# Layer-1 input projection: an eighth rotating slot for the weight-term buffers, with reworked slot indexing, reuse waits and prefetch distance

A Trainium2 kernel in raw Bass, reviewed for correctness before it was run.

## The reference

~~~python
import jax, jax.numpy as jnp
from jax import lax
import numpy as np
D_MODEL = 1024
BATCH = 1
SEQ = 2048
DEPTH = 2
DEC_BATCH = 8
DEC_SEQ = 16
PAST_LEN = 128
CHUNK = 64
N_PAST_CHUNKS = 8
PAST_BAND = N_PAST_CHUNKS * CHUNK
BAND = (N_PAST_CHUNKS + 1) * CHUNK
MIX_WIDTH = 3 * D_MODEL // 4
X_WIDTH = D_MODEL // 4
D_INNER = MIX_WIDTH + X_WIDTH
HD_A = 64
H_A = MIX_WIDTH // HD_A
REL_CLIP = 128
DK_B = 128
DV_B = 128
H_B = MIX_WIDTH // DK_B
H_X = 4
HD_X = X_WIDTH // H_X
N_MEM = 256
N_MIXERS = 2
N_A = (DEPTH + 1) // 2
N_B = DEPTH // 2
D_PROJ = 3 * MIX_WIDTH + X_WIDTH + D_INNER
EPS = 1e-6
NEG = -1e30
F32 = jnp.float32
kernel_name = 'hybrid_streaming_encoder_step'
def rmsnorm(x, g):
    x32 = x.astype(F32)
    y = x32 * lax.rsqrt(jnp.mean(x32 * x32, axis=-1, keepdims=True) + EPS)
    return (y * g.astype(F32)).astype(x.dtype)
def heads(t, h, d):
    return t.reshape(*t.shape[:-1], h, d)
def rel_bias_lookup(table, dist):
    idx = jnp.clip(dist, -REL_CLIP, REL_CLIP) + REL_CLIP
    return table[:, idx].astype(F32)
def band_attn_prompt(q, k, v, table):
    b, t = q.shape[:2]
    nc = t // CHUNK
    qc = q.reshape(b, nc, CHUNK, H_A, HD_A)
    pad = ((0, 0), (N_PAST_CHUNKS, 0), (0, 0), (0, 0), (0, 0))
    kp = jnp.pad(k.reshape(b, nc, CHUNK, H_A, HD_A), pad)
    vp = jnp.pad(v.reshape(b, nc, CHUNK, H_A, HD_A), pad)
    kb = jnp.concatenate([kp[:, j:j + nc] for j in range(N_PAST_CHUNKS + 1)], axis=2)
    vb = jnp.concatenate([vp[:, j:j + nc] for j in range(N_PAST_CHUNKS + 1)], axis=2)
    s = jnp.einsum('bcqhd,bckhd->bchqk', qc, kb).astype(F32) * (HD_A ** -0.5)
    dist = PAST_BAND + jnp.arange(CHUNK)[:, None] - jnp.arange(BAND)[None, :]
    s = s + rel_bias_lookup(table, dist)
    valid = (jnp.arange(BAND) // CHUNK)[None, :] >= (N_PAST_CHUNKS - jnp.arange(nc))[:, None]
    s = jnp.where(valid[None, :, None, None, :], s, NEG)
    p = jax.nn.softmax(s, axis=-1).astype(v.dtype)
    o = jnp.einsum('bchqk,bckhd->bcqhd', p, vb)
    return o.reshape(b, t, MIX_WIDTH)
def band_attn_sample(q, k, v, k_cache, v_cache, table):
    b, s_len = q.shape[:2]
    L = k_cache.shape[1]
    kk = jnp.concatenate([k_cache.astype(k.dtype), k], axis=1)
    vv = jnp.concatenate([v_cache.astype(v.dtype), v], axis=1)
    s = jnp.einsum('bqhd,bkhd->bhqk', q, kk).astype(F32) * (HD_A ** -0.5)
    dist = L + jnp.arange(s_len)[:, None] - jnp.arange(L + s_len)[None, :]
    s = s + rel_bias_lookup(table, dist)
    p = jax.nn.softmax(s, axis=-1).astype(v.dtype)
    o = jnp.einsum('bhqk,bkhd->bqhd', p, vv)
    return o.reshape(b, s_len, MIX_WIDTH)
def hgrn2_inputs(a, b, c, lb):
    q = heads(a, H_B, DK_B).astype(F32)
    z = heads(b, H_B, DK_B).astype(F32)
    i = heads(c, H_B, DV_B).astype(F32)
    lbh = lb.reshape(H_B, DK_B)
    log_f = jnp.logaddexp(jnp.log(lbh), jnp.log1p(-lbh) + jax.nn.log_sigmoid(z))
    k = (1.0 - lbh) * jax.nn.sigmoid(-z)
    return q, k, i, log_f
def hgrn2_block(S, q, k, i, log_f):
    t = q.shape[1]
    A = jnp.cumsum(log_f, axis=1)
    causal = jnp.tril(jnp.ones((t, t), dtype=bool))
    diff = A[:, :, None] - A[:, None, :]
    decay = jnp.exp(jnp.where(causal[None, :, :, None, None], diff, -jnp.inf))
    attn = jnp.einsum('bthk,btshk,bshk->bhts', q, decay, k)
    o = jnp.einsum('bhts,bshv->bthv', attn, i) + jnp.einsum('bthk,bhkv->bthv', q * jnp.exp(A), S)
    a_last = A[:, -1]
    S_new = jnp.exp(a_last)[..., None] * S + jnp.einsum('bshk,bshv->bhkv', k * jnp.exp(a_last[:, None] - A), i)
    return S_new, o
def hgrn2_prompt(q, k, i, log_f):
    b, t = q.shape[:2]
    nb = t // CHUNK
    def to_blocks(u):
        return u.reshape(b, nb, CHUNK, *u.shape[2:]).swapaxes(0, 1)
    S0 = jnp.zeros((b, H_B, DK_B, DV_B), F32)
    S, o = lax.scan(lambda S, xs: hgrn2_block(S, *xs), S0,
                    (to_blocks(q), to_blocks(k), to_blocks(i), to_blocks(log_f)))
    return S, o.swapaxes(0, 1).reshape(b, t, H_B, DV_B)
def hgrn2_out(o, g, dtype):
    o = rmsnorm(o, g.reshape(H_B, DV_B))
    return o.reshape(*o.shape[:-2], MIX_WIDTH).astype(dtype)
def mem_kv(mem, g, w):
    kv = rmsnorm(mem, g) @ w
    return heads(kv[..., :X_WIDTH], H_X, HD_X), heads(kv[..., X_WIDTH:], H_X, HD_X)
def cross_attn(q, mk, mv):
    s = jnp.einsum('bthd,bmhd->bhtm', q, mk.astype(q.dtype)).astype(F32) * (HD_X ** -0.5)
    p = jax.nn.softmax(s, axis=-1).astype(q.dtype)
    o = jnp.einsum('bhtm,bmhd->bthd', p, mv.astype(q.dtype))
    return o.reshape(*o.shape[:-2], X_WIDTH)
def in_proj(x, g, w):
    p = rmsnorm(x, g) @ w
    m = MIX_WIDTH
    return (p[..., :m], p[..., m:2 * m], p[..., 2 * m:3 * m],
            heads(p[..., 3 * m:3 * m + X_WIDTH], H_X, HD_X), p[..., 3 * m + X_WIDTH:])
def out_proj(x, mix_o, xq, mk, mv, gate, w):
    y = jnp.concatenate([mix_o, cross_attn(xq, mk, mv)], axis=-1) * jax.nn.silu(gate)
    return x + y @ w
def setup_inputs(seed: int = 0) -> dict:
    key = jax.random.key(seed)
    ks = jax.random.split(key, 18)
    band_len = min(PAST_BAND, PAST_LEN)
    def nrm(k, shape, s=1.0):
        return s * jax.random.normal(k, shape, F32)
    return {
        'x_prompt': nrm(ks[0], (BATCH, SEQ, D_MODEL)),
        'x_sample': nrm(ks[1], (DEC_BATCH, DEC_SEQ, D_MODEL)),
        'cache_a_k': nrm(ks[2], (N_A, DEC_BATCH, band_len, H_A, HD_A)),
        'cache_a_v': nrm(ks[3], (N_A, DEC_BATCH, band_len, H_A, HD_A)),
        'state_b': nrm(ks[4], (N_B, DEC_BATCH, H_B, DK_B, DV_B), 0.3),
        'cache_mem_k': nrm(ks[5], (DEPTH, DEC_BATCH, N_MEM, H_X, HD_X)),
        'cache_mem_v': nrm(ks[6], (DEPTH, DEC_BATCH, N_MEM, H_X, HD_X)),
        'mem_prompt': nrm(ks[7], (BATCH, N_MEM, D_MODEL)),
        'ln_g': 1.0 + nrm(ks[8], (DEPTH, D_MODEL), 0.02),
        'w_in': nrm(ks[9], (DEPTH, D_MODEL, D_PROJ), D_MODEL ** -0.5),
        'w_out': nrm(ks[10], (DEPTH, D_INNER, D_MODEL), D_INNER ** -0.5),
        'rel_bias_table': nrm(ks[11], (N_A, H_A, 2 * REL_CLIP + 1), 0.5),
        'lower_bounds': nrm(ks[12], (N_B, MIX_WIDTH)),
        'hgrn_norm_g': 1.0 + nrm(ks[13], (N_B, MIX_WIDTH), 0.02),
        'mem_norm_g': 1.0 + nrm(ks[14], (DEPTH, D_MODEL), 0.02),
        'w_mem_kv': nrm(ks[15], (DEPTH, D_MODEL, 2 * X_WIDTH), D_MODEL ** -0.5),
        'final_g': 1.0 + nrm(ks[16], (D_MODEL,), 0.02),
    }
def reference(x_prompt, x_sample, cache_a_k, cache_a_v, state_b, cache_mem_k, cache_mem_v, mem_prompt,
              ln_g, w_in, w_out, rel_bias_table, lower_bounds, hgrn_norm_g, mem_norm_g, w_mem_kv, final_g):
    lb_all = jnp.cumsum(jax.nn.softmax(lower_bounds.astype(F32), axis=0), axis=0)
    lb_all = lb_all - lb_all[:1]
    xp, xs = x_prompt, x_sample
    ak_p, av_p, sb_p, mk_pl, mv_pl, ak_s, av_s, sb_s = [], [], [], [], [], [], [], []
    for l in range(DEPTH):
        j = l // N_MIXERS
        mk_p, mv_p = mem_kv(mem_prompt, mem_norm_g[l], w_mem_kv[l])
        a_p, b_p, c_p, xq_p, g_p = in_proj(xp, ln_g[l], w_in[l])
        a_s, b_s, c_s, xq_s, g_s = in_proj(xs, ln_g[l], w_in[l])
        if l % N_MIXERS == 0:
            k_p, v_p = heads(b_p, H_A, HD_A), heads(c_p, H_A, HD_A)
            o_p = band_attn_prompt(heads(a_p, H_A, HD_A), k_p, v_p, rel_bias_table[j])
            k_s, v_s = heads(b_s, H_A, HD_A), heads(c_s, H_A, HD_A)
            o_s = band_attn_sample(heads(a_s, H_A, HD_A), k_s, v_s, cache_a_k[j], cache_a_v[j], rel_bias_table[j])
            keep = min(PAST_BAND, k_p.shape[1])
            ak_p.append(k_p[:, -keep:])
            av_p.append(v_p[:, -keep:])
            ak_s.append(k_s)
            av_s.append(v_s)
        else:
            S_p, o = hgrn2_prompt(*hgrn2_inputs(a_p, b_p, c_p, lb_all[j]))
            o_p = hgrn2_out(o, hgrn_norm_g[j], xp.dtype)
            S_s, o = hgrn2_block(state_b[j].astype(F32), *hgrn2_inputs(a_s, b_s, c_s, lb_all[j]))
            o_s = hgrn2_out(o, hgrn_norm_g[j], xs.dtype)
            sb_p.append(S_p.astype(xp.dtype))
            sb_s.append(S_s.astype(state_b.dtype))
        xp = out_proj(xp, o_p, xq_p, mk_p, mv_p, g_p, w_out[l])
        xs = out_proj(xs, o_s, xq_s, cache_mem_k[l], cache_mem_v[l], g_s, w_out[l])
        mk_pl.append(mk_p)
        mv_pl.append(mv_p)
    y_prompt = rmsnorm(xp, final_g)
    y_sample = rmsnorm(xs, final_g)
    return (y_prompt, y_sample, jnp.stack(ak_p), jnp.stack(av_p), jnp.stack(sb_p), jnp.stack(mk_pl), jnp.stack(mv_pl),
            jnp.stack(ak_s), jnp.stack(av_s), jnp.stack(sb_s))
_drawn_inputs = setup_inputs
def setup_inputs(seed=0):
    import zlib
    import numpy as np
    out = dict(_drawn_inputs(seed))
    spreads = {}
    factors = {'hgrn_norm_g': 6.024, 'mem_norm_g': 2.773, 'final_g': 2.858}
    for name, (base, spread) in spreads.items():
        noise = np.random.default_rng([zlib.crc32(name.encode()), seed]).standard_normal(out[name].shape)
        drawn = base * np.exp(spread * noise) if base else spread * noise
        out[name] = __import__('jax').numpy.asarray(drawn.astype(out[name].dtype))
    for name, factor in factors.items():
        out[name] = (out[name] * factor).astype(out[name].dtype)
    return out
~~~

## The kernel before

This version passed the check below.

Parts that the change does not touch are left out, as marked.

~~~python
from contextlib import ExitStack
import concourse.bass as bass
from concourse import mybir
F32 = mybir.dt.float32
F32R = mybir.dt.float32r
U32 = mybir.dt.uint32
ALU = mybir.AluOpType
ACT = mybir.ActivationFunctionType
AX_X = mybir.AxisListType.X
P = 128
D = 1024
KD = D // P
SEQ = 2048
NT = SEQ // P
TS = NT
NTOK = SEQ + P
SB, SL = 8, 16
MIX = 768
MG = MIX // P
HA, HD = 12, 64
HX = 4
NMEM = 256
XW = HX * HD
NG = (3 * MIX + XW + D) // P
CHUNK = 64
BAND = 640
CLIP = 128
EPS = 1e-6
DEPTH = 2
BIG = 1e30
GQ, GK, GV, GX, GG = 0, MG, 2 * MG, 3 * MG, 3 * MG + 2
HALF, SHALF = 2 * P, P // 2
PASSES, TERMS, WPAIRS = NT // 4, 7, NG // 2
STEPS = TERMS * WPAIRS
ORDER = [0, 1, 2] + list(range(GG // 2, NG // 2)) + list(range(3, GG // 2))
def place(step):
    p, r = divmod(step, STEPS)
    c, j = divmod(r, TERMS)
    return p, c, j
def column(q):
    p, c = divmod(q, WPAIRS)
    return WPAIRS - 1 - c if p % 2 else c
def kept(step):
    p, c, _ = place(step)
    return p > 0 and c == 0
def made(step):
    return step + 1 - TERMS * place(step)[0]
def scale_of(c, l):
    g = 2 * ORDER[c]
    return -HD ** -0.5 if GX <= g < GG or g < GK and l == 0 else 1.0
BLOCKS = [(0, 512), (512, 512), (1024, 384), (1408, 384), (1792, 384)]
NBLK = len(BLOCKS)
def wait(eng, sem, value):
    if not (isinstance(value, int) and value <= 0):
        eng.wait_ge(sem, value)
def counted(eng, value):
    return value if isinstance(value, int) else eng.to_reg(value)
# ... lines 58 to 70 left out
class Semaphores:
# ... lines 72 to 75 left out
    def __call__(self, name):
        self.held.append(self.ctx.enter_context(self.nc.semaphore(name)))
        return self.held[-1]
    def software(self, name):
        return self._software.enter_context(self.nc.semaphore(name))
# ... lines 81 to 112 left out
class Early:
    COUNT, TILES = 5, [TS, 0, 1, 2, 3]
# ... lines 115 to 144 left out
class Opening:
    RING = 5
    SWIDE = 2 * P + P
# ... lines 148 to 177 left out
    def load(self, sp, v, l, n):
# ... lines 179 to 184 left out
        for at, to, src, done in ((0, self.raw[0], part(mk, 0, 0), self.s_raw[0]), (1, self.raw[1], part(mk, 0, 1), self.s_raw[0]),
# ... lines 186 to 194 left out
            if n == at:
                sp.dma_start(to, src).then_inc(done, 16)
class Sample:
    STEPS = 4
# ... lines 199 to 245 left out
class Halves:
    SLOTS = TERMS + 2
    SUMS = {0: ((0, 0), (1, 1), ALU.add), 2: ((1, 0), (0, 0), ALU.subtract), 4: ((0, 1), (1, 1), ALU.subtract),
            5: ((0, 0), (0, 1), ALU.add), 6: ((1, 0), (1, 1), ALU.add)}
    PLAIN = {1: (0, 0), 3: (1, 1)}
    def __init__(self, nc, sem, l):
        self.nc, self.l = nc, l
        self.sum, self.hi, self.lo = {}, {}, {}
        self.s_raw, self.s_hi, self.s_lo, self.s_add = (sem(f"x{l}_{n}") for n in ("raw", "hi", "lo", "add"))
    def slot(self, i, sb, shadowed):
        n, l = HALF + (SHALF if i < TERMS else 0), self.l
        self.hi[i] = sb(f"x{l}_hi{i}", [P, 4, n], F32R)
# ... lines 258 to 268 left out
    def width(p):
        return HALF + (SHALF if p == 0 else 0)
    def of(self, store, p, j):
        whole = store[(TERMS * p + j) % self.SLOTS][:]
        return whole if whole.shape[2] == self.width(p) else whole.rearrange("p k n -> p (k n)")[:, 0:4 * HALF].rearrange("p (k n) -> p k n", n=HALF)
    def source(self, p, j):
        if p == 0:
            return self.raw0[self.PLAIN[j]][:] if j in self.PLAIN else self.of(self.sum, p, j)
        return self.of(self.sum, p, j) if j == 0 else {1: self.raw[0, 0], 2: self.raw[1, 0], 3: self.raw[1, 1],
                                                       4: self.raw[0, 1], 5: self.raw[0, 0], 6: self.spare}[j]
    MADE = {0: {0: 1, 2: 2, 4: 3, 5: 4, 6: 5}, 1: {0: 1, 6: 2, 2: 3, 5: 4, 4: 5}}
    def add(self, nc, dve, p, j):
        a, b, op = self.SUMS[j]
        raw = self.raw if p else self.raw0
        if p:
            dve.wait_ge(self.s_add, 5 * p + self.MADE[1][j] - 1)
            if j == 5:
                dve.wait_ge(self.s_lo, TERMS * p + 2)
        nc.vector.tensor_tensor(self.source(p, j), raw[a][:], raw[b][:], op).then_inc(self.s_add, 1)
    def high(self, nc, act, p, j):
        if j in self.SUMS:
            act.wait_ge(self.s_add, 5 * p + self.MADE[min(p, 1)][j])
        nc.scalar.copy(self.of(self.hi, p, j), self.source(p, j)).then_inc(self.s_hi, 1)
    def low(self, nc, dve, p, j):
        dve.wait_ge(self.s_hi, TERMS * p + j + 1)
        nc.vector.tensor_tensor(self.of(self.lo, p, j), self.source(p, j), self.of(self.hi, p, j).bitcast(F32),
                                ALU.subtract).then_inc(self.s_lo, 1)
class Terms:
    SUMS = {0: ((0, 0), (1, 1), ALU.add), 1: ((1, 0), (1, 1), ALU.add), 3: ((0, 0), (0, 1), ALU.add),
            5: ((1, 0), (0, 0), ALU.subtract), 6: ((0, 1), (1, 1), ALU.subtract)}
    PLAIN = {2: (1, 1), 4: (0, 0)}
    ON_DVE, ON_POOL = (0, 1, 3), (5, 6)
    def __init__(self, sem, l, w_in, tsum):
        self.l, self.tsum = l, tsum
        self.whole = 2 * TERMS * l
        self.pairs = w_in[l].rearrange("(k p) (c n) -> c p k n", p=P, n=2 * P)
        self.raw, self.first = [], []
        self.hi, self.lo, self.sum = {}, {}, {}
        self.s_w = [sem.software(f"pj{l}_w{i}") for i in range(2)]
        self.s_dve, self.s_pool, self.s_hi, self.s_lo, self.s_mm, self.s_free = (
            sem(f"pj{l}_{n}") for n in ("wdve", "wpool", "wh", "wl", "mm", "free"))
        self.s_tst = {j: sem(f"pj{l}_tst{j}") for j in range(TERMS)}
        self.s_tld = [sem(f"pj{l}_tld{j}") for j in range(TERMS)]
    def raws(self, buf, ahead):
        self.raw.append(buf)
        self.first.append(ahead)
        ahead.loads = [(buf[:], self.pairs[ORDER[len(self.raw) - 1]])]
    def term(self, j, sb, shadowed):
        l = self.l
        self.hi[j] = sb(f"pj{l}_wh{j}", [P, 4, P], F32R)
        with ExitStack() as shadow:
            self.sum[j] = shadowed(shadow)(f"pj{l}_wt{j}", [P, 4, P])
        self.lo[j] = sb(f"pj{l}_wl{j}", [P, 4, P], F32R)
    def raw_of(self, c, at):
        r, k = at
        return self.raw[c % 2][:, 4 * k:4 * k + 4, r * P:(r + 1) * P]
    def source(self, step):
        p, c, j = place(step)
        return self.raw_of(c, self.PLAIN[j]) if p == 0 and j in self.PLAIN else self.sum[j][:]
    def loaded(self, eng, c):
        if c < 2:
            self.first[c].wait(eng)
        else:
            eng.wait_ge(self.s_w[c % 2], 16 * (c // 2))
    def summed(self, eng, c, j):
        if j in self.ON_DVE:
            eng.wait_ge(self.s_dve, len(self.ON_DVE) * c + self.ON_DVE.index(j) + 1)
        else:
            eng.wait_ge(self.s_pool, len(self.ON_POOL) * c + self.ON_POOL.index(j) + 1)
    def freed(self, eng, step):
        old = step - TERMS
        if 0 <= old < self.whole:
            eng.wait_ge(self.s_mm, old + 1)
        elif old >= 0:
            eng.wait_ge(self.s_free, old + 1 - self.whole)
    def add(self, nc, eng, step):
        _, c, j = place(step)
        a, b, op = self.SUMS[j]
        self.loaded(eng, c)
        self.freed(eng, step)
        if TERMS <= step < self.whole + TERMS:
            eng.wait_ge(self.s_tst[j], 16 * c)
        on, done = (nc.vector, self.s_dve) if j in self.ON_DVE else (nc.gpsimd, self.s_pool)
        on.tensor_tensor(self.sum[j][:], self.raw_of(c, a), self.raw_of(c, b), op).then_inc(done, 1)
    def keep(self, sp, step):
        _, c, j = place(step)
        if j in self.PLAIN:
            self.loaded(sp, c)
            if TERMS <= step < self.whole + TERMS:
                sp.wait_ge(self.s_tst[j], 16 * c)
        else:
            self.summed(sp, c, j)
        sp.dma_start(self.tsum[c, j], self.source(step)).then_inc(self.s_tst[j], 16)
    def fetch(self, sp, step):
        p, _, j = place(step)
        c = column(step // TERMS)
        self.freed(sp, step)
        if p == 1 or p == 2 and c == WPAIRS - 1:
            sp.wait_ge(self.s_tst[j], 16 * (c + 1))
        sp.dma_start(self.sum[j][:], self.tsum[c, j]).then_inc(self.s_tld[j], 16)
    def high(self, nc, act, step):
        p, c, j = place(step)
        wait(act, self.s_mm, step - TERMS + 1)
        if p > 0:
            act.wait_ge(self.s_tld[j], 16 * ((p - 1) * (WPAIRS - 1) + c))
        elif j in self.PLAIN:
            self.loaded(act, c)
        else:
            self.summed(act, c, j)
        nc.scalar.mul(self.hi[j][:], self.source(step), scale_of(column(step // TERMS), self.l)).then_inc(self.s_hi, 1)
    def low(self, nc, dve, step):
        p, c, j = place(step)
        dve.wait_ge(self.s_hi, made(step) - self.whole)
        if p == 0 and j in self.SUMS:
            dve.wait_ge(self.s_tst[j], 16 * (c + 1))
        nc.vector.scalar_tensor_tensor(out=self.lo[j][:], in0=self.source(step), scalar=scale_of(column(step // TERMS), self.l),
                                       in1=self.hi[j][:].bitcast(F32), op0=ALU.mult, op1=ALU.subtract).then_inc(self.s_lo, 1)
class Room:
    WIDE = 2 * (HALF + SHALF)
    def outs(self, l, sb):
        self.out = [sb(f"pj{l}_out{i}", [P, 2, self.WIDE]) for i in range(2)]
        self.sig = sb(f"pj{l}_sig", [P, 2, self.WIDE])
    def more(self, l, sb):
        self.out.append(sb(f"pj{l}_out2", [P, 2, self.WIDE]))
        self.sig2 = [self.sig, sb(f"pj{l}_sig2", [P, 2, self.WIDE])]
    def sums(self, l, sb):
# ... lines 395 to 402 left out
def hybrid_encoder(nc, x_prompt, x_sample, cache_a_k, cache_a_v, state_b, cache_mem_k, cache_mem_v, mem_prompt,
# ... lines 404 to 407 left out
    with top, nc.allow_non_contiguous_dma(reason="channel vectors onto partitions, and the small bias table"):
        def dram(name, shape):
            return nc.dram_tensor(name, shape, F32, kind="Internal").ap()
        def sb_in(ctx):
            return lambda name, shape, dt=F32: ctx.enter_context(nc.sbuf_tensor(name, shape, dt))
        def sb_far_in(ctx):
            return lambda name, shape, dt=F32: ctx.enter_context(nc.sbuf_tensor(name, shape, dt, side="right"))
        def ps_in(ctx):
            return lambda name, shape, dt=F32: ctx.enter_context(nc.psum_tensor(name, shape, dt))
# ... lines 417 to 463 left out
        with Semaphores(nc, software) as sem3, ExitStack() as memory:
            with ExitStack() as outer:
                with Semaphores(nc, software) as sem1:
# ... lines 467 to 473 left out
                    with ExitStack() as ctx:
                        sb1, far1 = sb_in(ctx), sb_far_in(ctx)
                        x = Halves(nc, sem1, 1)
                        w = Terms(sem1, 1, w_in, tsum)
                        room = Room()
                        for i in (8, 7):
                            x.slot(i, far1, sb_far_in)
                        nat1 = far1("pj1_nat1", [P, D])
                        far1("pj1_wraw0_held", [P, KD, 2 * P])
# ... lines 483 to 488 left out
                        room.outs(1, sb1)
                        sb1("pj1_pad0", [P, 256])
                        x.slot(3, sb1, sb_in)
                        sb1("pj1_shift0", [P, 16])
                        w.term(0, sb1, sb_in)
                        sb1("pj1_pad1", [P, 496])
                        for i in (1, 2, 0, 4, 5, 6):
                            x.slot(i, sb1, sb_in)
                        sb1("pj1_shift1", [P, 16])
                        for j in range(1, TERMS):
                            w.term(j, sb1, sb_in)
                        room.sums(1, sb1)
                        room.more(1, sb1)
                        project(nc, 1, sem1, ps_in, locals(), x, w, lambda t: x_mid[t], proj, None, room, early, samp, None)
                woh = sb_in(memory)("woh1", [P, KD, D], F32R)
                with ExitStack() as shadow:
                    wor = sb_in(shadow)("wor1", [P, KD, D])
                wol = sb_in(memory)("wol1", [P, KD, D], F32R)
                o_s = sb_far_in(memory)("o_s1", [P, D])
# ... lines 508 to 510 left out
def begin(nc, sem, sb_in, ps_in, v, x, w, x_of, keep):
# ... lines 512 to 514 left out
    RING, PIECES, PER = 5, 8, 2
    order = ["m0", "m1", TS, 0, 1, 2, 3]
    S_ALL = len(order)
    s_in = [sem(f"bg_in{i}") for i in range(S_ALL)]
    HELD = [0, 1, 2, 3, 0, 1, 0, 1]
# ... lines 520 to 527 left out
    def mem_before(s):
        return sum(is_mem(i) for i in range(s))
    def mem_rows(s):
        return int(order[s][1])
    LAST = S_ALL - 1
# ... lines 533 to 538 left out
    with ExitStack() as ctx:
# ... lines 540 to 548 left out
        TP = [[ps(f"bg_tp{i}{h}", [P, 512]) for h in range(2)] for i in range(2)]
        KV = [ps(f"bg_kv{i}", [P, 512]) for i in range(4)]
        with nc.Block() as block:
# ... lines 552 to 659 left out
            def _(dve):
# ... lines 661 to 683 left out
                dve.wait_ge(s_gt, 1)
                nc.vector.tensor_tensor(lbd[:], lbraw[:], lbraw[:], ALU.subtract).then_inc(s_lbx, 1)
                for s in range(S_ALL):
                    if s + 2 < S_ALL:
# ... lines 688 to 778 left out
def project(nc, l, sem, ps_in, v, x, w, x_of, proj, keep, room, early, samp, opening):
    ident, g_ln, neg_half = v["ident"], v["g_ln"], v["neg_half"]
    ALL, TILES = PASSES * STEPS, 4 * (PASSES - 1)
# ... lines 782 to 788 left out
    TURNS = [(0, 0), (1, 0), (2, 0), (0, 1), (3, 1), (4, 1), (3, 0), (4, 0), (1, 1), (2, 1)]
    ON_ACT = [(2, 0), (4, 1), (4, 0), (2, 1)]
    LOWS = {5: 1, 6: 3, 8: 0, 10: 2, 12: 4, 13: 5, 14: 6}
    if l:
        x.evacuated = 8
    RAWS, TURNED = x.evacuated, len(TURNS) * l
# ... lines 795 to 802 left out
    COUNT = {plain: 0, gate: 1, forget: 2}
# ... lines 804 to 809 left out
    def rank(q):
        return sum(each(i) > 0 for i in range(q))
    def older(q):
        return max([i for i in range(q) if each(i)], default=0)
    def gates_stored(q, b):
        return 16 * sum(1 + 2 * (i < WPAIRS) for i in range(q) if kind_of(i) == forget and rank(i) % 2 == b)
    NOUT, LATER = (3, 13) if l else (2, 11)
    def stored(q):
        return 16 * sum(1 + 2 * (i < WPAIRS) for i in range(q % NOUT, q + 1, NOUT))
    with ExitStack() as ctx:
# ... lines 820 to 834 left out
        TP = ps(f"pj{l}_tp", [P, 512])
        SPACE = [B76[:, 0], B76[:, 1], B1[:], B52[:, 1], B4[:], B52[:, 0], TP[:], B3[:]]
        BANK = [B1[:], B52[:, 1], B4[:], B52[:, 0], B3[:], B76[:, 1], B76[:, 0]]
# ... lines 838 to 856 left out
        with nc.Block() as block:
            @block.sync
            def _(sp):
# ... lines 860 to 876 left out
                def load_sample(c, j):
                    tok = slice(SEQ, NTOK)
                    if (c, j) == (1, 2):
                        for q in range(WPAIRS - NOUT, WPAIRS):
                            sp.wait_ge(s_st[q % NOUT], stored(q))
                        for b in range(2):
                            sp.wait_ge(s_st2[b], gates_stored(WPAIRS, b))
                        sp.wait_ge(x.s_lo, TERMS * PASSES)
                        sp.wait_ge(s_tp, TURNED + 2 * TILES)
                        sp.wait_ge(s_mm, STEPS * (PASSES - 1))
                    for at, buf, src, s_in in (((1, 2), samp.q, proj[GQ:GQ + MG, :, tok], samp.s_ld),
                                               ((1, 5), samp.f, proj[GK:GK + MG, :, tok], samp.s_ld),
# ... lines 889 to 897 left out
                def load_band(c, j):
                    if (c, j) == (2, 2):
                        for i in range(2):
                            sp.wait_ge(s_st[i], stored(WPAIRS - 2 + i))
                        sp.wait_ge(x.s_lo, TERMS * PASSES)
                        sp.wait_ge(s_mm, STEPS * (PASSES - 1))
                    if 1 < c < 9 and j in (2, 5):
                        opening.load(sp, v, l, 2 * (c - 2) + j // 4)
# ... lines 906 to 911 left out
                    w.first[1].issue(sp)
                    for j in (0, 1, 3, 2, 4):
                        w.keep(sp, j)
                else:
                    w.keep(sp, 2)
                    w.keep(sp, 4)
                w.keep(sp, 5)
                w.keep(sp, 6)
                for t in range(ALL + 2 * TERMS):
                    step = t - 1 + TERMS
                    if t >= 1 and STEPS <= step < ALL and not kept(step):
                        w.fetch(sp, step)
                    step = t - 3 + TERMS
                    if t >= 3 and step < STEPS:
                        w.keep(sp, step)
                    if t >= 9 and (t - 9) % TERMS == 0 and pair(t - 9) < PASSES * WPAIRS and not each(pair(t - 9)):
                        store(pair(t - 9))
                    if t >= LATER and (t - LATER) % TERMS == 0 and pair(t - LATER) < PASSES * WPAIRS and each(pair(t - LATER)):
                        store(pair(t - LATER))
                    if l and place(t)[0] == PASSES - 1:
                        load_sample(*place(t)[1:])
                    if not l and place(t)[0] == PASSES - 1:
                        load_band(*place(t)[1:])
            @block.gpsimd
            def _(pool):
                def load_raw(c):
                    pool.wait_ge(w.s_dve, len(w.ON_DVE) * (c - 1))
                    pool.wait_ge(w.s_pool, len(w.ON_POOL) * (c - 1))
                    if TERMS * (c - 2) < w.whole:
                        pool.wait_ge(w.s_mm, TERMS * (c - 2) + 5)
                    else:
                        pool.wait_ge(w.s_lo, TERMS * (c - 2) + 5 - w.whole)
                    for j in w.PLAIN:
                        pool.wait_ge(w.s_tst[j], 16 * (c - 1))
                    pool.dma_start(w.raw[c % 2][:], w.pairs[ORDER[c]]).then_inc(w.s_w[c % 2], 16)
                def load_tile(i):
# ... lines 948 to 953 left out
                for j in w.ON_POOL:
                    w.add(nc, pool, j)
                for t in range(ALL):
                    step = t - 1 + TERMS
                    if t >= 1 and step < STEPS and step % TERMS in w.ON_POOL:
# ... lines 959 to 975 left out
            def _(act):
                def copy(step):
                    q, j = divmod(step, TERMS)
                    n = x.width(q // WPAIRS)
                    act.wait_ge(s_mm, step + 1)
                    if j == 0:
                        if q >= NOUT:
                            act.wait_ge(s_st[q % NOUT], stored(q - NOUT))
                        nc.scalar.copy(halves(q, 0, 0, "both"), twice(BANK[0][:, 0:n], n)).then_inc(s_cp, 1)
                    else:
                        row, h = (1, 0) if j == 1 else (0, 1)
                        nc.scalar.copy(half(q, row, h), BANK[j][:, 0:n]).then_inc(s_cp, 1)
                def sigmoid(q, row):
                    cols, sig = row_of(q, row), sig_of(q)
                    act.wait_ge(s_cb, 4 * q + 4)
                    wait(act, s_post, before(older(q) if l else q))
                    if l:
                        wait(act, s_st2[rank(q) % 2], gates_stored(q, rank(q) % 2))
# ... lines 994 to 1003 left out
                def evacuate(i, kh):
                    p, r = divmod(i, 4)
                    act.wait_ge(s_tp, TURNED + 2 * i + kh + 1)
                    act.wait_ge(x.s_lo, TERMS * (p + 1))
                    for k in range(4):
                        ins = nc.scalar.mul(x.raw[kh, r // 2][:, k, (r % 2) * P:(r % 2 + 1) * P], TP[:, k * P:(k + 1) * P],
                                            g_ln[:, l, 4 * kh + k:4 * kh + k + 1])
                        ins.then_inc(x.s_raw, 1) if k == 3 else None
                def first_half(n):
                    i, kh = TURNS[n]
                    act.wait_ge(s_tp, n + 1)
                    for k in range(4):
                        ins = nc.scalar.mul(x.raw0[kh, (i - 1) // 2][:, k, place_of(i)], SPACE[n % 8][:, k * P:(k + 1) * P],
                                            g_ln[:, l, 4 * kh + k:4 * kh + k + 1])
                    ins.then_inc(s_rawa, 1)
# ... lines 1019 to 1029 left out
                for t in range(ALL + 2 * TERMS):
                    if l == 0 and STEPS <= t < STEPS + TERMS * HA and t % TERMS == 2:
                        keep.widen(act, v["ext"], v["ext_row"], (t - STEPS) // TERMS)
                    if t >= 1 and t - 1 < ALL and (t - 1) % TERMS in (0, 1, 3):
                        copy(t - 1)
                    if l and 1 < t < TERMS:
                        x.high(nc, act, 0, t)
                    step = t - 2 + TERMS
                    if t >= 2 and w.whole <= step < STEPS:
                        w.high(nc, act, step)
                    step = t - 3 + TERMS
                    if STEPS <= step < ALL and not kept(step):
                        w.high(nc, act, step)
                    for row, lag in ((1, 8), (0, 9)):
                        q, r = divmod(t - lag, TERMS)
                        if r == 0 and 0 <= q < PASSES * WPAIRS and each(q):
                            sigmoid(q, row)
                    p, c, j = place(t)
                    if p < PASSES - 1:
                        if c in (1, 3, 5, 7) and j == 1:
# ... lines 1050 to 1056 left out
                        for at, term in ((2, 2), (3, 3), (4, 4), (5, 5), (6, 6)):
                            if (c, j) == (WPAIRS - 1, at):
                                act.wait_ge(s_mm, STEPS * (p + 1) - TERMS + term - 1)
                                x.high(nc, act, p + 1, term)
                    if l and p == PASSES - 1 and j == 5 and 6 <= c < 6 + samp.STEPS:
                        samp.carry(nc, act, c - 5)
            @block.vector
            def _(dve):
                def combine(step):
                    q, j = divmod(step, TERMS)
                    n = x.width(q // WPAIRS)
                    dve.wait_ge(s_mm, step + 1)
                    if j == 2:
                        dve.wait_ge(s_cp, 3 * q + 2)
                        to, what, op = halves(q, 0, 0, "down"), twice(BANK[2][:, 0:n], n), ALU.add
                    if j == 3:
                        dve.wait_ge(s_cp, 3 * q + 3)
                        dve.wait_ge(s_cb, 4 * q + 1)
                        to, what, op = halves(q, 0, 0, "both"), B52[:, :, 0:n], ALU.subtract
                    if j == 4:
                        dve.wait_ge(s_cb, 4 * q + 2)
# ... lines 1078 to 1106 left out
                def first_low(t):
                    if LOWS[t] in x.SUMS:
                        dve.wait_ge(s_mm, t)
                    x.low(nc, dve, 0, LOWS[t])
                if l == 0:
# ... lines 1112 to 1132 left out
                for t in range(ALL + 2 * TERMS):
                    if t >= 1 and t - 1 < ALL and (t - 1) % TERMS in (2, 3, 4, 6):
                        combine(t - 1)
                    if l and t <= 10 and t in LOWS:
                        first_low(t)
                    step = t - 1 + TERMS
                    if t >= 1 and step < STEPS and step % TERMS in w.ON_DVE:
                        w.add(nc, dve, step)
                    step = t - 5 + TERMS
                    if t >= 5 and w.whole <= step < STEPS:
                        w.low(nc, dve, step)
                    if l and t > 10 and t in LOWS:
                        first_low(t)
                    step = t - 4 + TERMS
                    if STEPS <= step < ALL and not kept(step):
                        w.low(nc, dve, step)
                    for row, lag in ((1, 9), (0, 10)):
                        q, r = divmod(t - lag, TERMS)
                        if r == 0 and 0 <= q < PASSES * WPAIRS and each(q):
                            gated(q, row)
                    p, c, j = place(t)
                    if p < PASSES - 1:
                        i = 4 * p + c // 2
# ... lines 1156 to 1181 left out
            def _(pe):
# ... lines 1183 to 1209 left out
                for step in range(ALL):
                    p, c, j = place(step)
                    q, n = pair(step), x.width(p)
                    if step < w.whole:
                        if j in w.PLAIN:
                            w.loaded(pe, c)
                        else:
# ... lines 1217 to 1219 left out
                    else:
                        if not kept(step):
                            pe.wait_ge(w.s_lo, made(step) - w.whole)
                        if c == (w.whole // TERMS if p == 0 else 0):
                            pe.wait_ge(x.s_lo, TERMS * p + (list(LOWS.values()).index(j) if l and p == 0 else j) + 1)
                    if j == 0 or j == 3:
                        wait(pe, s_cp, 3 * (q - 1) + (1 if j == 0 else 3))
                    if q and j:
                        pe.wait_ge(s_cb, 4 * (q - 1) + (2, 1, 2, 3, 4, 4)[j - 1])
                    if step < w.whole:
                        for k in range(4):
                            ins = nc.tensor.matmul(BANK[j][:, 0:n], w.source(step)[:, k], x.source(0, j)[:, k],
                                                   start=(k == 0), stop=(k == 3))
                        ins.then_inc(s_mm, 1)
                        continue
                    for k in range(4):
                        ins = nc.tensor.matmul(BANK[j][:, 0:n], w.lo[j][:, k], x.of(x.hi, p, j)[:, k], start=(k == 0), stop=False)
                    ins.then_inc(w.s_free, 1)
                    for k in range(4):
                        for i, y in enumerate((x.hi, x.lo)):
                            ins = nc.tensor.matmul(BANK[j][:, 0:n], w.hi[j][:, k], x.of(y, p, j)[:, k],
                                                   start=False, stop=(k == 3 and i == 1))
                    ins.then_inc(s_mm, 1)
                    if p < PASSES - 1 and c in (2, 4, 6, 8) and j in (1, 5):
                        turn(4 * p + c // 2 - 1, j // 4)
                if l == 0:
                    pe.wait_ge(x.s_raw, RAWS + 8 * (PASSES - 1))
                    keep_going(nc, TP, ident, 14)
class Next:
    MASKED, BLK = 6, P // 4
    ROWS, LATE_ROWS = (0, 1, 2, 3, 6, 7, 4, 5), (6, 7)
# ... lines 1251 to 1273 left out
def sample_mix(nc, sem, sb_in, sb_far_in, ps_in, v, o_s, woh, wol, wor, samp, ahead):
    ident, proj, seqmask, neg_half = v["ident"], v["proj"], v["seqmask"], v["neg_half"]
    l, LEVELS, QUADS, QR, H3 = 1, 5, 4, 32, MG // 2
    ROWS, PLAIN_ROWS = Next.ROWS, (4, 5)
# ... lines 1278 to 1287 left out
    with ExitStack() as ctx:
# ... lines 1289 to 1311 left out
        XA = ps("sm_X", [P, 4 * 512])
        X = [XA[:, 512 * i:512 * (i + 1)] for i in range(4)]
        TP = [ps(f"sm_TP{i}", [P, 512]) for i in range(2)]
        OB = ps("sm_OB", [P, 1024])
# ... lines 1316 to 1325 left out
        with nc.Block() as block:
# ... lines 1327 to 1348 left out
            def _(pool):
# ... lines 1350 to 1376 left out
                for r in PLAIN_ROWS:
                    pool.wait_ge(s_wh, r + 1)
                    nc.gpsimd.tensor_tensor(wol[:, ROWS[r]], wraw[r], woh[:, ROWS[r]].bitcast(F32), ALU.subtract).then_inc(s_wlp, 1)
                pool.wait_ge(s_ms, 1)
                nc.gpsimd.tensor_tensor(rs[:], ms[:], neg_half[:, 0:MG], ALU.pow).then_inc(s_rs, 1)
# ... lines 1382 to 1513 left out
            def _(dve):
                link = Chain(dve, c_dve)
                def place(i):
                    dve.wait_ge(s_lv, i + 1)
                    dve.wait_ge(c_pool, masked(i))
# ... lines 1519 to 1550 left out
                def weights_low(r):
                    k = ROWS[r]
                    dve.wait_ge(s_wh, r + 1)
                    nc.vector.scalar_tensor_tensor(out=wol[:, k], in0=wraw[r], scalar=gain(k), in1=woh[:, k].bitcast(F32),
                                                   op0=ALU.mult, op1=ALU.subtract).then_inc(s_wl, 1)
                link(nc.vector.tensor_reduce(ind[:], seqmask[:].rearrange("p (b two) -> p two b", two=2), AX_X, ALU.add))
                link(nc.vector.tensor_scalar(par[:], ind[:], -BIG, BIG, ALU.mult, ALU.add))
# ... lines 1558 to 1649 left out
def prompt_band(nc, l, sem, sb_in, sb_far_in, ps_in, v, early, opening):
    ident, proj, mem_kT, mem_v, seqmask = (v[n] for n in ("ident", "proj", "mem_kT", "mem_v", "seqmask"))
    PAIRS, RING, LOW = KD, Opening.RING, 3
    TILES = NT + 1
    U_ALL = TILES * PAIRS
    XP, QUADS, QR = HX // 2, 4, 32
    SWIDE = Opening.SWIDE
    FIRST = (6, 0, 7, 1, 2, 3, 4, 5)
# ... lines 1658 to 1672 left out
    with ExitStack() as ctx:
# ... lines 1674 to 1707 left out
        SC, TP = [six[:, 0], six[:, 1]], six[:, 2]
        OB = ps("pb_OB", [P, 512])
        OP = ps("pb_OP", [P, 512])
# ... lines 1711 to 1714 left out
        KEYS = [own, late, [opening.k2], [own[0]], [late[0]], [vspare[:, 0]], [own[0]], [late[0]]]
        VALS = [[vspare[:, 0], vspare[:, 1]], [vspare[:, 2], kspare], [opening.v2], [own[1]], [late[1]], [vspare[:, 1]],
                [vspare[:, 2]], [own[1]]]
        TURN = [OP[:], SC[0][:, 512:1024], SC[1][:, 512:1024]]
# ... lines 1719 to 1755 left out
        FROM = [[0, 1536], [896, 2432]]
# ... lines 1757 to 1766 left out
        with nc.Block() as block:
            @block.sync
            def _(sp):
# ... lines 1770 to 1775 left out
                def load_keys(T):
                    slot = T % RING
                    sp.dma_start(kring[:, :, slot * P:(slot + 1) * P], cols(GK, MG, T)).then_inc(s_ldk[T % 2], 16)
                def load_values(T):
                    wait(sp, s_tv, T)
# ... lines 1781 to 1920 left out
            def _(pe):
# ... lines 1922 to 1932 left out
                def scores_sample(u, p):
                    done = rounds_before(p + 1)
                    pe.wait_ge(s_kea, (done + 1) // 2)
                    pe.wait_ge(s_ked, done // 2)
                    wait(pe, s_min, 2 * u)
                    for qd in range(QUADS):
# ... lines 1939 to 1956 left out
                def scores(u):
# ... lines 1958 to 1981 left out
                    while at < n:
# ... lines 1983 to 1987 left out
                        for h in range(2):
# ... lines 1989 to 1992 left out
                            if done:
                                ins.then_inc(s_sc, done)
                        at += size
                def turn(u, h):
# ... lines 1997 to 2000 left out
                    to = turned_to(u, h)
                    pe.wait_ge(s_exp, done + 1)
                    if T == 0:
                        wait(pe, s_eva, done)
                        wait(pe, s_evd, done)
                    elif u % 2 == 0:
                        pe.wait_ge(s_exp if is_cross(T, p) else s_min, 2 * u + 3)
# ... lines 2008 to 2083 left out
                def turn_keys(n, T):
# ... lines 2085 to 2089 left out
                    else:
# ... lines 2091 to 2093 left out
                        pe.wait_ge(s_tkd, n)
                    turn_six(TP, lambda g: kring[:, g, slot * P:(slot + 1) * P]).then_inc(s_tk, 1)
                def project(job, first, last):
                    for n in range(first, last):
# ... lines 2098 to 2159 left out
            def _(dve):
# ... lines 2161 to 2227 left out
                def low_part(job, b):
                    dve.wait_ge(s_yh, 2 * job + b + 1)
                    nc.vector.tensor_tensor(y_of(yl, job, b), y_of(y, job, b),
                                            yh[job % 2][:, 4 * b:4 * b + 4].bitcast(F32).rearrange("p k n -> p (k n)"),
                                            ALU.subtract).then_inc(s_yl, 1)
                def add(job, half):
                    dve.wait_ge(s_op, 2 * job + half + 1)
# ... lines 2235 to 2407 left out
def prompt_hgrn(nc, l, sem, sb_in, ps_in, v, o_s, woh, wol, wor, ahead):
    ident, proj, mem_kT, mem_v, neg_half = (v[n] for n in ("ident", "proj", "mem_kT", "mem_v", "neg_half"))
    LEVELS, MASKED, STEPS, CHUNKS, LATE, BLK = 8, Next.MASKED, 7, 2 * KD, 11, Next.BLK
    JOBS = NT + 1
# ... lines 2412 to 2425 left out
    with ExitStack() as ctx:
# ... lines 2427 to 2450 left out
        SC = [ps(f"hg_SC{i}", [P, 512]) for i in range(3)]
        TP = ps("hg_TP", [P, 1024])
        OB = [ps(f"hg_OB{i}", [P, 512]) for i in range(2)]
        OP = ps("hg_OP", [P, 512])
        GROUPS = (0, 1, 2, 6, 3, 4, 5, 7)
# ... lines 2456 to 2478 left out
        with nc.Block() as block:
# ... lines 2480 to 2564 left out
            N_INIT = 3
# ... lines 2566 to 2758 left out
            def _(dve):
# ... lines 2760 to 2785 left out
                def low_part(job, c):
                    dve.wait_ge(s_yh, 2 * job + c + 1)
                    nc.vector.tensor_tensor(yl[:, 4 * c:4 * c + 4].rearrange("p k n -> p (k n)"), y[c][:],
                                            yh[:, 4 * c:4 * c + 4].bitcast(F32).rearrange("p k n -> p (k n)"),
                                            ALU.subtract).then_inc(s_yl, 1)
                def add(job, half):
                    dve.wait_ge(s_op, 2 * job + half + 1)
# ... lines 2793 to 2815 left out
                def step(t, i):
# ... lines 2817 to 2829 left out
                    nc.vector.tensor_tensor(tm[2 * m][:].unsqueeze(2), tot_m[:, :, 0], tot_m[:, :, 1], ALU.mult).then_inc(s_st, 1)
                def place(t, i):
                    dve.wait_ge(s_lv, LEVELS * t + i + 1)
                    if i:
# ... lines 2834 to 2852 left out
                def weights_low(r):
                    k = Next.ROWS[r]
                    nc.vector.scalar_tensor_tensor(out=wol[:, k], in0=wor[:, k], scalar=v["g_hgrn"][:, k:k + 1],
                                                   in1=woh[:, k].bitcast(F32), op0=ALU.mult, op1=ALU.subtract).then_inc(ahead.s_wl, 1)
                first_product(0)
                gate(0, 0)
# ... lines 2859 to 3022 left out
_INS = ['x_prompt', 'x_sample', 'cache_a_k', 'cache_a_v', 'state_b', 'cache_mem_k', 'cache_mem_v', 'mem_prompt',
        'ln_g', 'w_in', 'w_out', 'rel_bias_table', 'lower_bounds', 'hgrn_norm_g', 'mem_norm_g', 'w_mem_kv', 'final_g']
_OUTS = [(1, 2048, 1024), (8, 16, 1024), (1, 1, 512, 12, 64), (1, 1, 512, 12, 64), (1, 1, 6, 128, 128),
         (2, 1, 256, 4, 64), (2, 1, 256, 4, 64), (1, 8, 16, 12, 64), (1, 8, 16, 12, 64), (1, 8, 6, 128, 128)]
def kernel(**inputs):
# ... lines 3028 to 3033 left out
    for name in _INS:
        a = _np.ascontiguousarray(inputs[name])
        arrays[f"in_{name}_dram"] = a
        args.append(nc.dram_tensor(f"in_{name}_dram", a.shape, _mybir.dt.from_np(a.dtype), kind="ExternalInput").ap())
    for i, shape in enumerate(_OUTS):
        args.append(nc.dram_tensor(f"out_{i}_dram", shape, F32, kind="ExternalOutput").ap())
# ... lines 3040 to 3043 left out
~~~

## The change

The projection of layer 1 keeps seven weight-term slots (`hi`, and `sum` sharing storage with `lo`), one per term. The change gives layer 1 eight slots and indexes them by the running count of terms made, `(made(step) - 1) % self.sets`, so that loads and splits can run one step further ahead of the tensor engine. `used_last` and `older` find the last step that uses a slot's former contents, including columns kept across two passes. The waits in `freed`, `add`, `fetch` and `high` are rewritten for the new distance, while layer 0 keeps seven slots.

~~~diff
--- before.py
+++ after.py
@@ -44,8 +44,10 @@
     p, c, _ = place(step)
     return p > 0 and c == 0
 def made(step):
     return step + 1 - TERMS * place(step)[0]
+def used_last(n):
+    return n + TERMS * (n // (STEPS - TERMS))
 def scale_of(c, l):
     g = 2 * ORDER[c]
     return -HD ** -0.5 if GX <= g < GG or g < GK and l == 0 else 1.0
 BLOCKS = [(0, 512), (512, 512), (1024, 384), (1408, 384), (1792, 384)]
@@ -297,10 +299,11 @@
     SUMS = {0: ((0, 0), (1, 1), ALU.add), 1: ((1, 0), (1, 1), ALU.add), 3: ((0, 0), (0, 1), ALU.add),
             5: ((1, 0), (0, 0), ALU.subtract), 6: ((0, 1), (1, 1), ALU.subtract)}
     PLAIN = {2: (1, 1), 4: (0, 0)}
     ON_DVE, ON_POOL = (0, 1, 3), (5, 6)
+    SETS = (TERMS, TERMS + 1)
     def __init__(self, sem, l, w_in, tsum):
-        self.l, self.tsum = l, tsum
+        self.l, self.tsum, self.sets = l, tsum, self.SETS[l]
         self.whole = 2 * TERMS * l
         self.pairs = w_in[l].rearrange("(k p) (c n) -> c p k n", p=P, n=2 * P)
         self.raw, self.first = [], []
         self.hi, self.lo, self.sum = {}, {}, {}
@@ -318,14 +321,16 @@
         self.hi[j] = sb(f"pj{l}_wh{j}", [P, 4, P], F32R)
         with ExitStack() as shadow:
             self.sum[j] = shadowed(shadow)(f"pj{l}_wt{j}", [P, 4, P])
         self.lo[j] = sb(f"pj{l}_wl{j}", [P, 4, P], F32R)
+    def slot(self, step):
+        return (made(step) - 1) % self.sets
     def raw_of(self, c, at):
         r, k = at
         return self.raw[c % 2][:, 4 * k:4 * k + 4, r * P:(r + 1) * P]
     def source(self, step):
         p, c, j = place(step)
-        return self.raw_of(c, self.PLAIN[j]) if p == 0 and j in self.PLAIN else self.sum[j][:]
+        return self.raw_of(c, self.PLAIN[j]) if p == 0 and j in self.PLAIN else self.sum[self.slot(step)][:]
     def loaded(self, eng, c):
         if c < 2:
             self.first[c].wait(eng)
         else:
@@ -334,23 +339,25 @@
         if j in self.ON_DVE:
             eng.wait_ge(self.s_dve, len(self.ON_DVE) * c + self.ON_DVE.index(j) + 1)
         else:
             eng.wait_ge(self.s_pool, len(self.ON_POOL) * c + self.ON_POOL.index(j) + 1)
+    def older(self, step):
+        n = made(step) - 1 - self.sets
+        return used_last(n) if n >= 0 else -1
     def freed(self, eng, step):
-        old = step - TERMS
+        old = self.older(step)
         if 0 <= old < self.whole:
             eng.wait_ge(self.s_mm, old + 1)
+            eng.wait_ge(self.s_tst[place(old)[2]], 16 * (place(old)[1] + 1))
         elif old >= 0:
             eng.wait_ge(self.s_free, old + 1 - self.whole)
     def add(self, nc, eng, step):
         _, c, j = place(step)
         a, b, op = self.SUMS[j]
         self.loaded(eng, c)
         self.freed(eng, step)
-        if TERMS <= step < self.whole + TERMS:
-            eng.wait_ge(self.s_tst[j], 16 * c)
         on, done = (nc.vector, self.s_dve) if j in self.ON_DVE else (nc.gpsimd, self.s_pool)
-        on.tensor_tensor(self.sum[j][:], self.raw_of(c, a), self.raw_of(c, b), op).then_inc(done, 1)
+        on.tensor_tensor(self.source(step), self.raw_of(c, a), self.raw_of(c, b), op).then_inc(done, 1)
     def keep(self, sp, step):
         _, c, j = place(step)
         if j in self.PLAIN:
             self.loaded(sp, c)
@@ -364,26 +371,28 @@
         c = column(step // TERMS)
         self.freed(sp, step)
         if p == 1 or p == 2 and c == WPAIRS - 1:
             sp.wait_ge(self.s_tst[j], 16 * (c + 1))
-        sp.dma_start(self.sum[j][:], self.tsum[c, j]).then_inc(self.s_tld[j], 16)
+        if self.sets > TERMS and step - TERMS >= STEPS and not kept(step - TERMS):
+            sp.wait_ge(self.s_hi, made(step - TERMS) - self.whole)
+        sp.dma_start(self.source(step), self.tsum[c, j]).then_inc(self.s_tld[j], 16)
     def high(self, nc, act, step):
         p, c, j = place(step)
-        wait(act, self.s_mm, step - TERMS + 1)
+        wait(act, self.s_mm, self.older(step) + 1)
         if p > 0:
             act.wait_ge(self.s_tld[j], 16 * ((p - 1) * (WPAIRS - 1) + c))
         elif j in self.PLAIN:
             self.loaded(act, c)
         else:
             self.summed(act, c, j)
-        nc.scalar.mul(self.hi[j][:], self.source(step), scale_of(column(step // TERMS), self.l)).then_inc(self.s_hi, 1)
+        nc.scalar.mul(self.hi[self.slot(step)][:], self.source(step), scale_of(column(step // TERMS), self.l)).then_inc(self.s_hi, 1)
     def low(self, nc, dve, step):
         p, c, j = place(step)
         dve.wait_ge(self.s_hi, made(step) - self.whole)
         if p == 0 and j in self.SUMS:
             dve.wait_ge(self.s_tst[j], 16 * (c + 1))
-        nc.vector.scalar_tensor_tensor(out=self.lo[j][:], in0=self.source(step), scalar=scale_of(column(step // TERMS), self.l),
-                                       in1=self.hi[j][:].bitcast(F32), op0=ALU.mult, op1=ALU.subtract).then_inc(self.s_lo, 1)
+        nc.vector.scalar_tensor_tensor(out=self.lo[self.slot(step)][:], in0=self.source(step), scalar=scale_of(column(step // TERMS), self.l),
+                                       in1=self.hi[self.slot(step)][:].bitcast(F32), op0=ALU.mult, op1=ALU.subtract).then_inc(self.s_lo, 1)
 class Room:
     WIDE = 2 * (HALF + SHALF)
     def outs(self, l, sb):
         self.out = [sb(f"pj{l}_out{i}", [P, 2, self.WIDE]) for i in range(2)]
@@ -494,9 +503,9 @@
                         sb1("pj1_pad1", [P, 496])
                         for i in (1, 2, 0, 4, 5, 6):
                             x.slot(i, sb1, sb_in)
                         sb1("pj1_shift1", [P, 16])
-                        for j in range(1, TERMS):
+                        for j in range(1, w.sets):
                             w.term(j, sb1, sb_in)
                         room.sums(1, sb1)
                         room.more(1, sb1)
                         project(nc, 1, sem1, ps_in, locals(), x, w, lambda t: x_mid[t], proj, None, room, early, samp, None)
@@ -917,10 +926,10 @@
                     w.keep(sp, 4)
                 w.keep(sp, 5)
                 w.keep(sp, 6)
                 for t in range(ALL + 2 * TERMS):
-                    step = t - 1 + TERMS
-                    if t >= 1 and STEPS <= step < ALL and not kept(step):
+                    step = t - 1 + w.sets
+                    if STEPS <= step < ALL and not kept(step):
                         w.fetch(sp, step)
                     step = t - 3 + TERMS
                     if t >= 3 and step < STEPS:
                         w.keep(sp, step)
@@ -1036,9 +1045,9 @@
                         x.high(nc, act, 0, t)
                     step = t - 2 + TERMS
                     if t >= 2 and w.whole <= step < STEPS:
                         w.high(nc, act, step)
-                    step = t - 3 + TERMS
+                    step = t - 3 + w.sets
                     if STEPS <= step < ALL and not kept(step):
                         w.high(nc, act, step)
                     for row, lag in ((1, 8), (0, 9)):
                         q, r = divmod(t - lag, TERMS)
@@ -1142,9 +1151,9 @@
                     if t >= 5 and w.whole <= step < STEPS:
                         w.low(nc, dve, step)
                     if l and t > 10 and t in LOWS:
                         first_low(t)
-                    step = t - 4 + TERMS
+                    step = t - 4 + w.sets
                     if STEPS <= step < ALL and not kept(step):
                         w.low(nc, dve, step)
                     for row, lag in ((1, 9), (0, 10)):
                         q, r = divmod(t - lag, TERMS)
@@ -1232,13 +1241,13 @@
                                                    start=(k == 0), stop=(k == 3))
                         ins.then_inc(s_mm, 1)
                         continue
                     for k in range(4):
-                        ins = nc.tensor.matmul(BANK[j][:, 0:n], w.lo[j][:, k], x.of(x.hi, p, j)[:, k], start=(k == 0), stop=False)
+                        ins = nc.tensor.matmul(BANK[j][:, 0:n], w.lo[w.slot(step)][:, k], x.of(x.hi, p, j)[:, k], start=(k == 0), stop=False)
                     ins.then_inc(w.s_free, 1)
                     for k in range(4):
                         for i, y in enumerate((x.hi, x.lo)):
-                            ins = nc.tensor.matmul(BANK[j][:, 0:n], w.hi[j][:, k], x.of(y, p, j)[:, k],
+                            ins = nc.tensor.matmul(BANK[j][:, 0:n], w.hi[w.slot(step)][:, k], x.of(y, p, j)[:, k],
                                                    start=False, stop=(k == 3 and i == 1))
                     ins.then_inc(s_mm, 1)
                     if p < PASSES - 1 and c in (2, 4, 6, 8) and j in (1, 5):
                         turn(4 * p + c // 2 - 1, j // 4)
~~~

## The check

The check is the build for the chip, then a run in the instruction-level simulator with its race detector on. The run must end, and the outputs must be finite and agree with the reference within bounds. The ways it can end:

A. it passes
B. a data race: two accesses to the same memory (SBUF, PSUM or DRAM) that nothing orders, a PSUM bank conflict among them
C. a semaphore race: a wait that different increments can meet, or an increment or clear that is not ordered with a wait and can change what the wait sees
D. deadlock or hang: instructions wait on each other for ever, whether the build finds the cycle, the simulator stops, or the run times out
E. NaN or inf turns up in an output or on the way
F. wrong values: finite, but they differ from the reference by more than the check allows
G. a read of memory that was never written or still holds another tile's data, or an access out of bounds
H. the build refuses the kernel: no space, an operand or instruction that the hardware rules do not allow, or a check of the builder such as low-precision accumulation
I. the chip stops the program with an error

## The review, before the run

Constants: TERMS 7, WPAIRS 14, STEPS 98, ALL 392; for layer 1, `whole` = 14 and `sets` = 8.

**Slot arithmetic: safe.**
- With `sets` = 7, `slot` equals j, so layer 0 keeps its indexing.
- `used_last(90)` = 90 and `used_last(91)` = 98, the kept column's second use. `used_last(182)` = 196.
- A kept step has the same `made` as its first use, so the PE reads the right `hi` and `lo`.

**Reuse of hi: safe.** `high` waits `s_mm` for `older(step) + 1`, the last reader.

**Reuse of sum/lo: safe if the counts are sound.**
- `add` and `fetch` go through `freed`.
- `low` of a PLAIN term now writes a slot that once held a sum. `low(16)` overwrites slot 0, which `keep(8)` stored from. `low(15)` comes first on DVE and waits `s_tst[1]` >= 48, which covers `keep(8)`. `low(18)` is covered by `low(17)` in the same way.

**s_tld: safe.**
- Two fetches of one j can now overlap, and the new `s_hi` wait on `step - TERMS` closes that.
- It is skipped after a kept column. There, `fetch(98p+7)` at SP t = 98p follows the store of pair 14p-2. That store should need ACT copies which come after `high(98p-7)`.

**Deadlock: none found.** SP fetches at t = step-7, ACT splits at step-5 and DVE at step-4. Each waits only on earlier work. The `s_tst` waits in `freed` name stores issued several trips before.

**Space.** One more term costs 4 KiB per partition. It is allocated after the aligned pads, so only `room.sums` and `room.more` move. The total cannot be checked from the visible lines.

**s_tst[j]: the least trustworthy place.** The old `add` had `eng.wait_ge(self.s_tst[j], 16 * c)` for steps 7 to 20. It protected the sum, and it also kept the next store on `s_tst[j]` from being issued before the previous one had landed. The replacement in `freed` waits on the term of `step - 8`, which is a different j. `keep` of a summed term waits only `summed`; the explicit `s_tst` wait in `keep` survives for PLAIN terms only.

- Step 7 (c=1, j=0): `older(7)` = -1, so `add(7)` waits on no store. `keep(7)` can issue on `s_tst[0]` while `keep(0)` is in flight. `add(8)` then waits `s_tst[0]` >= 16, which increments from either DMA can meet.
- Step 12 (j=5): `add(12)` waits `s_tst[4]`. `keep(5)` was queued after `keep(4)`, so it is not covered. `add(13)` then waits `s_tst[5]` >= 16 with both stores possibly in flight.
- Step 41 (c=5, j=6): the Pool `add(41)` needs `s_free` >= 20, meaning PE step 33. `low(34)`, which waits `s_tst[6]` >= 80, is not needed. On DVE `add(38)` precedes `low(34)` in trip t = 32, so `keep(38)` does not order it either. `keep(41)` and `keep(34)` can therefore both feed that wait. Before the change, `freed` named step 34, which implied `low(34)`.
- For steps from 21 on, j = 0, 1, 3 are covered because DVE runs `low(step-7)` before `add(step)`. j = 5 is covered through `keep(step-2)`.

The Trainium skill's "DMA: Bandwidth & Descriptors" says that a DMA's 16 increments come from engines finishing independently. Two DMAs in flight on one semaphore can thus satisfy a threshold before the first has landed. Order within one ring does not help, since one engine may have posted for both stores and another for neither. The code respects this for PLAIN stores and for `s_tld`, but no longer for summed stores. If the first wait is met by a mixture, `add(8)` also overwrites slot 0 under `keep(0)`.

**Numerics and shapes:** unchanged.

The chance of a pass rests on a hidden ordering, or on the detector treating one SP queue's increments as ordered.

A 24%, B 9%, C 57%, D 3%, E 0.5%, F 1%, G 1%, H 4%, I 0.5%
Forecast: C

## The result

The version failed with a semaphore race.

~~~text
SemaphoreRace: SP (I-21397) increments semaphore 157:pj1_tst0 from 16 to 32 and is not ordered after DVE (I-24908)'s wait for it >= 16, which can be met by SP (I-21383) (incremented it to 16) and also by this update: on hardware the wait may pass after either.
~~~

## The repair

A later version passed the same check. Against the failing version:

~~~diff
--- before.py
+++ after.py
@@ -341,26 +341,32 @@
         else:
             eng.wait_ge(self.s_pool, len(self.ON_POOL) * c + self.ON_POOL.index(j) + 1)
     def older(self, step):
         n = made(step) - 1 - self.sets
         return used_last(n) if n >= 0 else -1
     def freed(self, eng, step):
         old = self.older(step)
         if 0 <= old < self.whole:
             eng.wait_ge(self.s_mm, old + 1)
-            eng.wait_ge(self.s_tst[place(old)[2]], 16 * (place(old)[1] + 1))
         elif old >= 0:
             eng.wait_ge(self.s_free, old + 1 - self.whole)
     def add(self, nc, eng, step):
         _, c, j = place(step)
         a, b, op = self.SUMS[j]
         self.loaded(eng, c)
         self.freed(eng, step)
+        if TERMS <= step < self.whole + TERMS:
+            eng.wait_ge(self.s_tst[j], 16 * c)
+        old = self.older(step)
+        if 0 <= old < self.whole and old % TERMS in self.SUMS:
+            self.summed(eng, old // TERMS + 1, old % TERMS)
+        if self.sets > TERMS and j in self.ON_POOL and step - TERMS >= self.whole:
+            eng.wait_ge(self.s_lo, made(step - TERMS) - self.whole)
         on, done = (nc.vector, self.s_dve) if j in self.ON_DVE else (nc.gpsimd, self.s_pool)
         on.tensor_tensor(self.source(step), self.raw_of(c, a), self.raw_of(c, b), op).then_inc(done, 1)
     def keep(self, sp, step):
         _, c, j = place(step)
         if j in self.PLAIN:
             self.loaded(sp, c)
             if TERMS <= step < self.whole + TERMS:
                 sp.wait_ge(self.s_tst[j], 16 * c)
         else:
~~~

## Which parts matter

Each of these was run through the same check:

- only the part of the repair at lines 350 to 350 (from `eng.wait_ge(self.s_tst[place(old)[2]], 16 * (place(old)[1] + 1))`) of the failing version: failed with a data race ("RaceCondition: Single-core race (core 0) / WRITE(pj1_wt0) without proper synchronization with prior op READ(pj1_wt0) that updates pj1_tst0 to 16, but this WRITE only waited on pj1_tst0 >= 0. The prior op is SDMA packets on HWDGE queue of SP (qSPDynamicHW) engines 0,1,2,3,4,5,6,7,8,9,10,11,12,13,14,15 (#649 on engine 0). / Prior Instruction I-21383 :  SP DMACopy wait:S[pj1_wdve]>=1 out=[dt.float32@tsum_set:[[512, 128], [1, 512]]] in=[dt.float32@pj1_wt0_set:[[512, 128], [1, 512]]] queue=qSPDynamicHW mode=Copy oob_is_err=True cce_op=AluOpType.bypass single_")
- only the part of the repair at lines 358 to 358 (from `on, done = (nc.vector, self.s_dve) if j in self.ON_DVE else (nc.gpsimd`) of the failing version: passed the check

## Why

**The fault.** Layer 1 has 8 slots, so in pass 0 `older(step)` is -1 up to step 7 and `step - 8` from step 8 on. The weights are used whole in steps 0 to 13. The change dropped this line from `add`:

`eng.wait_ge(self.s_tst[j], 16 * c)`

It put this one into `freed`:

`eng.wait_ge(self.s_tst[place(old)[2]], 16 * (place(old)[1] + 1))`

The old line did two jobs. It kept the sum from being overwritten under its store. It also kept the next store on the same semaphore from being issued before the last had landed, because `keep` of a summed term waits only on `summed`. The new line is meant for the first job only.

**The message, counted out.**
- Step 0 (c=0, j=0): `keep(0)` reads slot 0 and takes `pj1_tst0` from 0 to 16.
- Step 7 (c=1, j=0): `made(7) - 1 - 8` = -1, so `older` is -1 and `add(7)` waits on no store.
- `keep(7)` needs `s_dve` >= 3·1+0+1 = 4, which `add(7)` supplies. It takes `pj1_tst0` from 16 to 32.
- Step 8 (c=1, j=1): n = 9-1-8 = 0 and `older` = 0, so DVE waits `s_tst[0]` >= 16 and then writes slot 0. This is the fifth DVE sum, so `keep(7)` does not need it.

Nothing orders `keep(7)` after that wait, and nothing makes it start after `keep(0)` has landed. This is the reported pair. Among the lines shown, `add(8)` is the only DVE wait for 16 on that semaphore.

Step 13 has the same shape. `add(13)` waits `s_tst[5]` >= 16, while `keep(12)` needs only `s_pool` >= 3. The printed message names one pair and says nothing of this one.

**What removes it.** The insertion at line 358, run alone, passed the check. It holds three waits.
- `s_tst[j]` >= `16 * c` for steps 7 to 20. `add(7)` now waits for `keep(0)`, so `keep(7)` cannot be issued earlier. The two stores are no longer in flight together, so this is a cure and not a silencing. By reading, it is the part that the reported pair needs.
- `self.summed(eng, old // TERMS + 1, old % TERMS)`. A slot can pass from one engine to another. For example, `add(14)` on DVE takes slot 6 from step 6, and its `s_pool` >= 4 names `add(13)`, which has itself waited for `keep(6)`. Once line 350 is gone, this carries the protection across engines.
- `s_lo` for Pool sums from step 21 on. `low(step - 7)` waits for the previous store on that semaphore, so the next store must follow it. By reading, this closes the review's step 41.

**What does not remove it.** Deleting line 350 alone turned the failure into a data race on `pj1_wt0`: the write "only waited on pj1_tst0 >= 0", against `keep(0)`'s read. So line 350 did guard the buffer. With the insertion present it may stay or go; both versions passed.

The passing runs keep the eighth slot, `used_last`, the prefetch distance and the `s_hi` wait in `fetch`, so none of these is enough to cause the failure.

**Not settled.** The three waits at line 358 were not run separately. Whether the second is needed while line 350 stays, and whether the check would have reported step 41 without the third, is not run.

## On a chip

It can do harm on a chip: the skill page on DMA says that two DMAs in flight on one semaphore can together reach a threshold before the first has landed, which was observed on trn2. Here `add(8)` could then overwrite slot 0 while `keep(0)` is still reading it, leaving wrong weights in `tsum[0, 0]` for the later passes that fetch them. How often the two stores would really overlap is not shown.

## The review in hindsight

The review forecast C and named the reported pair: "Step 7 (c=1, j=0): `older(7)` = -1, so `add(7)` waits on no store." It went on to say that `add(8)`'s wait for 16 can be met by either store.

The deciding step was to ask what the removed `s_tst[j]` wait had ordered besides the buffer, and to find that `keep` of a summed term has no such wait of its own. It then checked with numbers that the replacement names a different j.

It also closed the escape that both stores sit on one SP queue, by recalling that the 16 increments come from engines that finish independently.

The consequence it gave, `add(8)` overwriting slot 0 under `keep(0)`, concerns the same buffer and the same store as the data race seen when line 350 was deleted alone; the printed part of that message does not name the writing instruction. Its step 41 case agrees with the `s_lo` wait in the repair, but no run shows that case by itself. The lines it called safe (slot arithmetic, reuse of `hi`, `s_tld`) stand in the version that passed, and so does the allocation, whose total it could not check.

## What to carry to other kernels

When a buffer's rotation distance changes, list everything each old wait ordered: a wait that protects a buffer may also be what keeps two DMAs on one semaphore from being in flight together. If semaphores stay indexed by term while slots rotate by another count, the reuse wait can name a different semaphore from the one the next store will increment. For each threshold, check that the next DMA on that semaphore that the threshold does not count cannot be issued until the counted ones have landed; sharing one queue does not give that order.
